# A change to a kernel

A Trainium2 kernel in Tile. Each change is traced through the code before it is run; then its result is given, and at the end why.

## The inputs

From the reference program:

~~~python
D_MODEL = 1024
BATCH = 1
SEQ = 256
DEPTH = 2
CHUNK = 64
D_POOL = D_MODEL // 4
POOL_WINDOWS = (2, 4, 8, 16)
N_POOL_GROUPS = len(POOL_WINDOWS)
POOL_GROUP = D_POOL // N_POOL_GROUPS
D_GMLP = 3 * D_MODEL // 8
GMLP_HEADS = 4
GMLP_HEAD_DIM = D_GMLP // GMLP_HEADS
GMLP_BLOCK = 128
D_CONV = D_MODEL - D_POOL - D_GMLP
CONV_WIDTH = 31
D_MIX = D_POOL + D_GMLP + D_CONV
D_IN = D_POOL + 2 * D_GMLP + 2 * D_CONV
D_FF = 2816
N_EXPERTS = 8
TOP_K = 2
D_FF_EXPERT = 3584
N_DENSE = (DEPTH + 1) // 2
N_MOE = DEPTH // 2
EPS = 1e-6
kernel_name = "hybrid_pool_gmlp_conv_moe_trunk"
_drawn_inputs = setup_inputs
def setup_inputs(seed: int = 0) -> dict:
    key = jax.random.key(seed)
    k = jax.random.split(key, 26)
    f32 = jnp.float32
    nrm = lambda kk, shape, s: jax.random.normal(kk, shape, f32) * s
    return {
        "x": nrm(k[0], (BATCH, SEQ, D_MODEL), 1.0),
        "norm1_g": 1.0 + nrm(k[1], (DEPTH, D_MODEL), 0.05),
        "w_in": nrm(k[2], (DEPTH, D_MODEL, D_IN), D_MODEL ** -0.5),
        "pool_w": nrm(k[3], (DEPTH, N_POOL_GROUPS, POOL_GROUP, POOL_GROUP), POOL_GROUP ** -0.5),
        "pool_scale": 1.0 + nrm(k[4], (DEPTH, D_POOL), 0.1),
        "gm_norm_g": 1.0 + nrm(k[5], (DEPTH, D_GMLP), 0.05),
        "gm_ws": nrm(k[6], (DEPTH, GMLP_HEADS, GMLP_BLOCK, GMLP_BLOCK), 0.5 * GMLP_BLOCK ** -0.5),
        "gm_b": 1.0 + nrm(k[7], (DEPTH, GMLP_HEADS, GMLP_BLOCK), 0.1),
        "conv_dw_w": nrm(k[8], (DEPTH, CONV_WIDTH, D_CONV), CONV_WIDTH ** -0.5),
        "conv_dw_b": nrm(k[9], (DEPTH, D_CONV), 0.02),
        "conv_ln_g": 1.0 + nrm(k[10], (DEPTH, D_CONV), 0.05),
        "conv_ln_b": nrm(k[11], (DEPTH, D_CONV), 0.02),
        "conv_pw_w": nrm(k[12], (DEPTH, D_CONV, D_CONV), D_CONV ** -0.5),
        "conv_pw_b": nrm(k[13], (DEPTH, D_CONV), 0.02),
        "w_out": nrm(k[14], (DEPTH, D_MIX, D_MODEL), D_MIX ** -0.5),
        "norm2_g": 1.0 + nrm(k[15], (DEPTH, D_MODEL), 0.05),
        "ffn_wg": nrm(k[16], (N_DENSE, D_MODEL, D_FF), D_MODEL ** -0.5),
        "ffn_wu": nrm(k[17], (N_DENSE, D_MODEL, D_FF), D_MODEL ** -0.5),
        "ffn_wd": nrm(k[18], (N_DENSE, D_FF, D_MODEL), D_FF ** -0.5),
        "moe_router": nrm(k[19], (N_MOE, D_MODEL, N_EXPERTS), D_MODEL ** -0.5),
        "moe_wg": nrm(k[20], (N_MOE, N_EXPERTS, D_MODEL, D_FF_EXPERT), D_MODEL ** -0.5),
        "moe_wu": nrm(k[21], (N_MOE, N_EXPERTS, D_MODEL, D_FF_EXPERT), D_MODEL ** -0.5),
        "moe_wd": nrm(k[22], (N_MOE, N_EXPERTS, D_FF_EXPERT, D_MODEL), D_FF_EXPERT ** -0.5),
        "final_g": 1.0 + nrm(k[23], (D_MODEL,), 0.05),
    }
def setup_inputs(seed=0):
    import zlib
    import numpy as np
    out = dict(_drawn_inputs(seed))
    spreads = {}
    factors = {}
    for name, (base, spread) in spreads.items():
        noise = np.random.default_rng([zlib.crc32(name.encode()), seed]).standard_normal(out[name].shape)
        drawn = base * np.exp(spread * noise) if base else spread * noise
        out[name] = __import__('jax').numpy.asarray(drawn.astype(out[name].dtype))
    for name, factor in factors.items():
        out[name] = (out[name] * factor).astype(out[name].dtype)
    return out
~~~

## The kernel

This version passes the check below. Parts that the changes do not touch are left out, as marked.

~~~python
from collections import deque
from contextlib import ExitStack
import numpy as np
import concourse.bass as bass
import concourse.tile as tile
from concourse import mybir
from concourse._compat import with_exitstack
F32 = mybir.dt.float32
F32R = mybir.dt.float32r
I32 = mybir.dt.int32
AF = mybir.ActivationFunctionType
ALU = mybir.AluOpType
AX = mybir.AxisListType
P = 128
D = 1024
S = 256
NT = 2
DEPTH = 2
KD = D // P
DC = 384
NCT = DC // P
HEADS = 4
HD = DC // HEADS
CW = 31
DPOOL = 256
DFF = 2816
NFC = DFF // 256
E = 8
DFE = 3584
NEC = DFE // 512
EPS = 1e-6
QW = 1024
WINDOWS = (2, 4, 8, 16)
HALO = 16
GROUPS = (("c0", 256), ("c1", 256), ("c2", 256), ("a", DPOOL), ("v", DC), ("u", DC))
LOOKAHEAD = 4
RAW = 2048
# ... lines 38 to 43 stand in the diff
FILL = [(11, 0), (4, 0), (1, 0), (21, 0), (0, 0), (0, 0), (18, 7), (0, 13), (0, 3), (11, 13), (1, 0), (0, 0), (0, 0), (0, 0), (3, 0), (6, 0), (99, 99)]
PC_DW = 0
PC_DWB = PC_DW + NCT * CW
PC_LNG = PC_DWB + NCT
PC_LNB = PC_LNG + NCT
PC_PWB = PC_LNB + NCT
PC_PS = PC_PWB + NCT
PC_GMB = PC_PS + 2
PC_N = PC_GMB + HEADS
CC_ID = 0
CC_TRI = CC_ID + P
CC_IOTA = CC_TRI + P
CC_LT = CC_IOTA + P
CC_N = CC_LT + E * E
CM_F = 0
CM_H = CM_F + 4 * P
CM_P = CM_H + 4 * HALO
CM_N = CM_P + 4 * HALO
class Stream:
    def __init__(self, load, split, chunks, slots):
        self.load, self.split = load, split
        self.pieces, self.units = [], []
        for ap, sizes, *more in chunks:
            whole = bool(more and more[0])
            per = more[1] if len(more) > 1 else max(1, RAW // max(sizes))
            at = 0
            for j in range(0, len(sizes), per):
                group = sizes[j:j + per]
                off = 0
                for n in group:
                    self.units.append((len(self.pieces), off, n, off + n == sum(group), whole))
                    off += n
                b, at0 = (ap, at) if len(ap.shape) == 2 else (ap[at // RAW], at % RAW)
                self.pieces.append(b[:, at0:at0 + off])
                at += off
        self.tiles, self.parts, self.slots = {}, {}, deque(slots)
        self.loaded = self.cut = self.used = self.freed = 0
    def mark(self):
        return dict(self.tiles), dict(self.parts), deque(self.slots), self.loaded, self.cut, self.used, self.freed
    def back(self, mark):
        tiles, parts, slots, self.loaded, self.cut, self.used, self.freed = mark
        self.tiles, self.parts, self.slots = dict(tiles), dict(parts), deque(slots)
    def loads(self, upto=None):
        while self.slots and self.loaded < min(len(self.pieces) if upto is None else upto, len(self.pieces)):
            self.tiles[self.loaded] = self.slots.popleft()
            self.load(self.tiles[self.loaded], self.pieces[self.loaded])
            self.loaded += 1
    def release(self, i):
        self.slots.append(self.tiles.pop(i))
        self.loads()
    def pump(self, ahead=LOOKAHEAD, pool=False):
        while self.cut < min(self.freed + ahead, len(self.units)):
            i, off, n, last, whole = self.units[self.cut]
            src = self.tiles[i][:, off:off + n]
            self.parts[self.cut] = src if whole else self.split(src, n, pool)
            self.cut += 1
            if last and not whole:
                self.release(i)
    def get(self):
        self.used += 1
        return self.parts.pop(self.used - 1)
    def done(self, pool=False):
        i, _, _, last, whole = self.units[self.freed]
        self.freed += 1
        if last and whole:
            self.release(i)
        self.pump(pool=pool)
@with_exitstack
def trunk_kernel(ctx, tc, x_in, w_in, w_out, ffn_gu, ffn_d, moe_g, moe_u, moe_d, router,
                 params, gains, gm_gain, gm_wsT, pool_w, conv_pw, consts, pool_m, out):
    nc = tc.nc
    PS = bass.MemoryType.PSUM
    con = ctx.enter_context(tc.tile_pool(name="con", bufs=1))
    raw = ctx.enter_context(tc.tile_pool(name="raw", bufs=1))
    spl = ctx.enter_context(tc.tile_pool(name="spl", bufs=LOOKAHEAD))
    acc = ctx.enter_context(tc.tile_pool(name="acc", bufs=4, space=PS))
    gup = ctx.enter_context(tc.tile_pool(name="gup", bufs=2, space=PS))
    tpp = ctx.enter_context(tc.tile_pool(name="tpp", bufs=2, space=PS))
    wk = ctx.enter_context(tc.tile_pool(name="wk", bufs=2))
    hp = ctx.enter_context(tc.tile_pool(name="hp", bufs=1))
    ctx.enter_context(tc.manual_schedule())
    V, A, G, T = nc.vector, nc.scalar, nc.gpsimd, nc.tensor
    ring = [raw.tile([P, RAW], F32, name="wraw%d" % i) for i in range(NRAW)]
    def load(w, src):
        nc.sync.dma_start(out=w[:, :src.shape[1]], in_=src)
    def split(src, n, pool):
        hi = spl.tile([P, QW], F32R, tag="whi", name="whi")
        lo = spl.tile([P, QW], F32R, tag="wlo", name="wlo")
        A.activation(hi[:, :n], src, AF.Copy)
        (G if pool else V).tensor_tensor(out=lo[:, :n], in0=src, in1=hi[:, :n], op=ALU.subtract)
        return hi, lo
    chunks = []
    for l in range(DEPTH):
        col = 0
        for _, width in GROUPS:
            n = QW // width * width
            chunks.append((w_in[l][:, col * KD:(col + width) * KD], [n] * (width * KD // n), False,
                           RAW // n if l or col > 256 else 1))
            col += width
        for i in range(2):
            chunks.append((w_out[l, i], [QW] * 4, i == 0))
        if l == 0:
            for c in range(NFC + 1):
                if c < NFC:
                    chunks.append((ffn_gu[c], [QW] * 4))
                if c:
# ... lines 150 to 163 stand in the diff
    A.dma_start(out=cst[:], in_=consts)
    ident = cst[:, CC_ID:CC_ID + P]
    tri = cst[:, CC_TRI:CC_TRI + P]
    iota1 = cst[:, CC_IOTA:CC_IOTA + P]
    x = con.tile([P, NT, D], F32, name="x")
    def load_x(t):
        for hf in range(2):
            nc.sync.dma_start(out=x[:, t, hf * 512:(hf + 1) * 512],
                              in_=x_in[t * P:(t + 1) * P, hf * 512:(hf + 1) * 512])
    par = con.tile([P, DEPTH, PC_N], F32, name="par")
    mh = con.tile([P, 1], F32, name="mh")
    V.memset(mh[:], -0.5)
    one = con.tile([P, 1], F32, name="one")
    V.memset(one[:], 1.0)
    ones = one[:].broadcast_to([P, P])
    rt = con.tile([P, KD, E], F32, name="rt")
    sel = con.tile([P, NT, E], F32, name="sel")
    gate = con.tile([P, NT, E], F32, name="gate")
    pos = con.tile([P, NT, E], F32, name="pos")
    def split_x(ps, hi, lo):
        A.activation(hi, ps, AF.Copy)
        V.tensor_tensor(out=lo, in0=ps, in1=hi, op=ALU.subtract)
    def mm3(ps, xh, xl, wh, wl, start, stop):
        T.matmul(ps, xh, wh, start=start, stop=False)
        T.matmul(ps, xh, wl, start=False, stop=False)
        T.matmul(ps, xl, wh, start=False, stop=stop)
    def mm_unit(ps, xh, xl, w, k0, n, width, last=KD, started=False):
        for kk in range(n):
            sl = slice(kk * width, (kk + 1) * width)
            k = k0 + kk
            mm3(ps, xh[:, k, :], xl[:, k, :], w[0][:, sl], w[1][:, sl],
                k == 0 and not started, k == last - 1)
    def rsqrt(dst, src, scalar1, op0):
        V.tensor_scalar(out=dst, in0=src, scalar1=scalar1, scalar2=EPS, op0=op0, op1=ALU.add)
        G.tensor_tensor(out=dst, in0=dst, in1=mh[:], op=ALU.pow)
    def gain(i):
        g = wk.tile([P, D], F32, tag="gain", name="gain", bufs=2)
        nc.sync.dma_start(out=g[:], in_=gains[i:i + 1, :].broadcast_to([P, D]))
        return g
    def transposes(src, n):
        ps = tpp.tile([P, 4, P], F32, tag="tp", name="tps")
        for j in range(n):
            T.transpose(ps[:, j, :], src[:, j * P:(j + 1) * P], ident)
        return ps
    def rms_start(t, hold=None):
        hs = hold[0][t] if hold else [wk.tile([P, 512], F32, tag="h", name="h", bufs=3) for _ in range(2)]
        return hs, wk.tile([P, 2], F32, tag="ss", name="ss"), hold and hold[1]
    def rms_half(t, hf, state, add=None):
        hs, ss, g = state
        sl = slice(hf * 512, (hf + 1) * 512)
        xs = x[:, t, sl]
        if add is not None:
            V.tensor_tensor(out=xs, in0=add[:], in1=xs, op=ALU.add)
        if g:
            V.tensor_tensor(out=hs[hf][:], in0=xs, in1=g[:, sl], op=ALU.mult)
        A.activation(add[:] if g else hs[hf][:], xs, AF.Square, scale=1.0 / 32.0, accum_out=ss[:, hf:hf + 1])
    def rms_root(state):
        ss = state[1]
        rsqrt(ss[:, 0:1], ss[:, 0:1], ss[:, 1:2], ALU.add)
    def rms_end(t, g, state):
        hs, ss, left = state
        if left:
            return hs, ss
        for hf in range(2):
            sl = slice(hf * 512, (hf + 1) * 512)
            V.scalar_tensor_tensor(out=hs[hf][:], in0=x[:, t, sl], scalar=ss[:, 0:1], in1=g[:, sl],
                                   op0=ALU.mult, op1=ALU.mult)
        return hs
    def rms(t, g, add=None, hold=None):
        state = rms_start(t, hold)
        for hf in range(2):
            rms_half(t, hf, state, add and add[hf])
        rms_root(state)
        return rms_end(t, g, state)
    def across(name, t, shape=(KD, P), dtype=F32R):
        return hp.tile([P, *shape], dtype, tag="%s%d" % (name, t), name=name)
    def flipper():
        hh, hl = [None] * NT, [None] * NT
        def put(t, hs):
            hh[t], hl[t] = across("hh", t), across("hl", t)
            for q in range(2):
                ps = transposes(hs[q], 4)
                split_x(ps[:], hh[t][:, 4 * q:4 * q + 4, :], hl[t][:, 4 * q:4 * q + 4, :])
        return hh, hl, put
# ... lines 248 to 265 left out
    def mixing(l, mx, hh, hl, second):
        pool = mx.pool
        tmp = lambda name: wk.tile([P, 512], F32, tag="h", name=name, bufs=3)
        small = lambda name: pool.tile([P, S], F32, tag="th", name=name, bufs=3)
        cb = pool.tile([P, NCT, CW - 1 + S], F32, name="cb")
        mix_f = pool.tile([P, NT, 4, P], F32, name="mixf")
        banks = [gup.tile([P, 2, S], F32, tag="gu", name="ps_conv") for _ in range(2)]
        sums = [banks[c % 2][:, c // 2, :] for c in range(NCT)]
        part = pool.tile([P, S], F32, name="part")
        waiting, side = [], []
        plan = iter(FILL)
        def fill():
            n, m = next(plan)
# ... lines 279 to 281 left out
            while n and any(q for _, q in waiting):
                c, q = max(((c, q) for c, q in waiting if q), key=lambda w: (w[0] % 2 != fill.last, len(w[1])))
                fill.last = c % 2
                q.pop(0)()
                n -= 1
        fill.last = None
        turn = [0]
        def done():
            W.done(pool=POOLED[min(turn[0], len(POOLED) - 1)] == "p")
            turn[0] += 1
# ... lines 292 to 309 left out
        def conv(c, n=0):
            rest = [lambda k=k: tap(c, k, n) for k in range(n, CW)]
            side.extend(lambda k=k: tap(c, k, n) for k in range(n))
            if n:
                side.append(lambda: waiting.append((c, rest)))
            else:
                waiting.append((c, rest))
# ... lines 317 to 329 left out
        pc = [acc.tile([P, 512], F32, tag="acc", name="ps_c") for _ in range(2)]
        us = [W.get() for _ in range(4)]
# ... lines 332 to 344 left out
        ps = acc.tile([P, 512], F32, tag="acc", name="ps_c")
        us = [W.get() for _ in range(2)]
# ... lines 347 to 358 left out
        pa = acc.tile([P, 512], F32, tag="acc", name="ps_a")
        us = [W.get() for _ in range(2)]
# ... lines 361 to 371 left out
        pv = [acc.tile([P, 512], F32, tag="acc", name="ps_v") for _ in range(NT)]
# ... lines 373 to 387 left out
        for t in range(NT):
            v = tmp("vn")[:, :DC]
            ss = pool.tile([P, 1], F32, tag="ssv", name="ssv", bufs=2)
# ... lines 391 to 394 left out
        pu = [acc.tile([P, 512], F32, tag="acc", name="ps_u") for _ in range(NT)]
        pz = [None] * NT
        for q in range(4):
# ... lines 398 to 401 left out
            if q == 0:
                fill()
                for t in range(NT):
                    v, ss = vn[t]
# ... lines 406 to 410 left out
                    pz[t] = acc.tile([P, 512], F32, tag="acc", name="ps_z")
# ... lines 412 to 423 left out
        po = [[acc.tile([P, 512], F32, tag="acc", name="ps_o") for _ in range(2)] for _ in range(NT)]
# ... lines 425 to 449 left out
        us = [W.get() for _ in range(4)]
# ... lines 451 to 454 left out
        ps = tpp.tile([P, 4, P], F32, tag="tp", name="ps_ct")
# ... lines 456 to 458 left out
    def conv_b(ps, mx, tmp):
        st = mx.pool.tile([P, 6], F32, tag="st", name="st", bufs=2)
        mv = mx.pool.tile([P, 2], F32, tag="mv", name="mv", bufs=2)
        pf = ps[:, :NCT, :].rearrange("p c s -> p (c s)")
        V.bn_stats(st[:], pf)
        V.bn_aggr(mv[:], st[:])
        V.tensor_scalar(out=mv[:, 1:2], in0=mv[:, 1:2], scalar1=EPS, scalar2=None, op0=ALU.add)
        G.tensor_tensor(out=mv[:, 1:2], in0=mv[:, 1:2], in1=mh[:], op=ALU.pow)
        xn = tmp("xn")[:, :DC]
        V.tensor_scalar(out=xn, in0=pf, scalar1=mv[:, 0:1], scalar2=mv[:, 1:2],
                        op0=ALU.subtract, op1=ALU.mult)
        return xn
    def conv_c(l, xn, tmp):
        ps = transposes(xn, NCT)
# ... lines 473 to 478 left out
        ps = tpp.tile([P, 4, P], F32, tag="tp", name="pps")
# ... lines 480 to 488 left out
    def pool_a(t, aS, cm, small):
        ps = tpp.tile([P, 512], F32, tag="tp", name="ps_m")
        for g in range(4):
            r, f = 64 * (g % 2), (g // 2) * P
            a = aS[t][:, g * 64:(g + 1) * 64]
            full, first, prev = (cm[:, m + g * n:m + (g + 1) * n]
# ... lines 495 to 504 left out
    def pool_b(l, t, dT, pbd, mix_f):
        ps = tpp.tile([P, 512], F32, tag="tp", name="ps_b")
        for c in range(2):
            T.matmul(ps[:, c * P:(c + 1) * P], pbd[:, c, :], dT[:, c * P:(c + 1) * P], start=True, stop=True)
        for c in range(2):
            sc = par[:, l, PC_PS + c:PC_PS + c + 1]
            A.activation(mix_f[:, t, c, :], ps[:, c * P:(c + 1) * P], AF.Copy, scale=sc)
    def ffn(ff, hh, hl, second, g_next):
        y = []
        def swish(gu):
            s = ff.tile([P, 256], F32, tag="silu", name="silu", bufs=4)
            A.activation(s[:], gu[:, :256], AF.Silu)
            V.tensor_tensor(out=s[:], in0=s[:], in1=gu[:, 256:], op=ALU.mult)
            return s
        def flip_act(s):
            ah = ff.tile([P, 2, P], F32R, tag="ah", name="ah", bufs=4)
            al = ff.tile([P, 2, P], F32R, tag="al", name="al", bufs=4)
            ps = transposes(s, 2)
            split_x(ps[:, :2, :], ah[:], al[:])
            return ah, al
        def down(c, t, j, a, u):
            for hf in range(2):
                sl = slice(hf * 512, (hf + 1) * 512)
                mm3(y[t][hf][:], a[0][:, j, :], a[1][:, j, :], u[0][:, sl], u[1][:, sl],
                    c == 0 and j == 0, c == NFC - 1 and j == 1)
        act = None
        for c in range(NFC):
            if c:
                gu = [gup.tile([P, 512], F32, tag="gu", name="ps_gu") for _ in range(NT)]
            else:
                gu = [acc.tile([P, 512], F32, tag="acc", name="ps_gu0") for _ in range(NT)]
            held = c in (0, NFC - 1)
            us = []
            for q in range(4):
                us.append(W.get())
                for t in range(1 if held else NT):
                    if c == 0 and q == 3:
                        second()
                    mm_unit(gu[t][:], hh[t], hl[t], us[q], 2 * q, 2, 512)
                if not held:
                    W.done()
                if c == 1 and q == 1:
                    act = [flip_act(s[t]) for t in range(NT)]
            if held:
                s0 = swish(gu[0])
                for q in range(4):
                    mm_unit(gu[1][:], hh[1], hl[1], us[q], 2 * q, 2, 512)
                    W.done()
                s = [s0, swish(gu[1])]
            else:
                s = [swish(gu[t]) for t in range(NT)]
            if c == 0:
                y += [[acc.tile([P, 512], F32, tag="acc", name="ffn_y") for _ in range(2)] for _ in range(NT)]
            if c == NFC - 1:
                break
            if act:
                for j in range(2):
                    u = W.get()
                    for t in range(NT):
                        down(c - 1, t, j, act[t], u)
                    W.done()
            if c:
                act = [flip_act(s[t]) for t in range(NT)]
        last = [flip_act(s[0])]
        us = [W.get() for _ in range(4)]
        def products(t, i):
            if i == 2 and t == 0:
                last.append(flip_act(s[1]))
            down(NFC - 2 + i // 2, t, i % 2, (act if i < 2 else last)[t], us[i])
        return products, y
    def boundary(products, ps, g, put, early, hold=None):
# ... lines 576 to 579 left out
        for i in range(4):
# ... lines 581 to 583 left out
            if i < 2:
                W.done(pool=i == 1)
            if early and i == 2:
                state = rms_start(1, hold)
                rms_half(1, 0, state, ps[1][0])
        if not early:
            state = rms_start(1, hold)
            rms_half(1, 0, state, ps[1][0])
        rms_half(1, 1, state, ps[1][1])
        rms_root(state)
        W.done()
        hs1 = rms_end(1, g, state)
        W.done()
        return hs0, hs1
    lt = cst[:, CC_LT:CC_LT + E * E].rearrange("p (a b) -> p a b", a=E)
    def logits(t, hh, hl, rts):
        ps = acc.tile([P, 512], F32, tag="acc", name="ps_r")
        for k in range(KD):
            T.matmul(ps[:, :2 * E], hh[t][:, k, :], rts[:, k, :], start=(k == 0), stop=False)
            T.matmul(ps[:, :2 * E], hl[t][:, k, :], rts[:, k, :], start=False, stop=(k == KD - 1))
        return ps
    def choose(t, ps, ss, mo):
        L = mo.tile([P, E], F32, tag="L", name="L", bufs=2)
        A.activation(L[:], ps[:, E:2 * E], AF.Copy)
        V.tensor_tensor(out=L[:], in0=ps[:, :E], in1=L[:], op=ALU.add)
        V.tensor_scalar(out=L[:], in0=L[:], scalar1=ss, scalar2=None, op0=ALU.mult)
        La = L[:].unsqueeze(2).broadcast_to([P, E, E])
        Lb = L[:].unsqueeze(1).broadcast_to([P, E, E])
        gt = mo.tile([P, E, E], F32, tag="gt", name="gt")
        eq = mo.tile([P, E, E], F32, tag="eq", name="eq")
        V.tensor_tensor(out=eq[:], in0=Lb, in1=La, op=ALU.is_equal)
        V.tensor_tensor(out=gt[:], in0=Lb, in1=La, op=ALU.is_gt)
        V.tensor_tensor(out=eq[:], in0=eq[:], in1=lt, op=ALU.mult)
        V.tensor_tensor(out=gt[:], in0=gt[:], in1=eq[:], op=ALU.add)
        rank = mo.tile([P, E], F32, tag="rank", name="rank", bufs=2)
        V.tensor_reduce(out=rank[:], in_=gt[:], axis=AX.X, op=ALU.add)
        V.tensor_scalar(out=sel[:, t, :], in0=rank[:], scalar1=2.0, scalar2=None, op0=ALU.is_lt)
        return L
    def places(t):
        ps = acc.tile([P, 512], F32, tag="acc", name="ps_p")
        T.matmul(ps[:, :E], tri, sel[:, t, :], start=True, stop=(t == 0))
        if t:
            T.matmul(ps[:, :E], ones, sel[:, 0, :], start=False, stop=True)
        V.scalar_tensor_tensor(out=pos[:, t, :], in0=ps[:, :E], scalar=1.0, in1=sel[:, t, :],
                               op0=ALU.add, op1=ALU.mult)
    def weigh_a(t, L, sv, vs):
        V.tensor_tensor(out=sv[:], in0=sel[:, t, :], in1=L[:], op=ALU.mult)
        V.tensor_reduce(out=vs[:], in_=sv[:], axis=AX.X, op=ALU.add)
        V.tensor_scalar(out=vs[:], in0=vs[:], scalar1=-0.5, scalar2=None, op0=ALU.mult)
    def weigh_b(t, L, sv, vs):
        A.activation(sv[:], L[:], AF.Tanh, bias=vs[:])
    def weigh_c(t, sv):
        V.tensor_scalar(out=sv[:], in0=sv[:], scalar1=0.5, scalar2=0.5, op0=ALU.mult, op1=ALU.add)
        V.tensor_tensor(out=gate[:, t, :], in0=sv[:], in1=sel[:, t, :], op=ALU.mult)
    def count(mo):
        ps = acc.tile([P, 512], F32, tag="acc", name="ps_n")
# ... lines 640 to 648 stand in the diff
        V.tensor_copy(mosti[:], most[:])
# ... lines 650 to 827 stand in the diff
                nc.sync.dma_start(out=out[t * P:(t + 1) * P, hf * 512:(hf + 1) * 512], in_=h[:])
    load_x(0)
    W.loads(1)
    g = gain(0)
    W.loads(2)
    load_x(1)
    mix_ctx = tc.tile_pool(name="mx0", bufs=1)
    mx = Mix()
    mx.pool = mix_ctx.__enter__()
    W.loads(4)
    small_loads(0, mx, 0)
    W.loads(6)
    small_loads(0, mx, 1)
    W.loads(NRAW)
    hh, hl, put = flipper()
    hs0 = rms(0, g)
    W.pump(1, pool=True)
    put(0, hs0)
    W.pump(2)
    state = rms_start(1)
    for hf in range(2):
        rms_half(1, hf, state)
    rms_root(state)
    W.pump(3)
    hs1 = rms_end(1, g, state)
    W.pump()
    gf = gain(DEPTH)
    products, ps = mixing(0, mx, hh, hl, lambda: put(1, hs1))
    hh, hl, put = flipper()
    hs0, hs1 = boundary(products, ps, gf, put, True)
    mix_ctx.__exit__(None, None, None)
    with tc.tile_pool(name="ff", bufs=2) as ff:
        g = gain(1)
        products, ps = ffn(ff, hh, hl, lambda: put(1, hs1), g)
        nc.sync.dma_start(out=rt[:], in_=router)
        hh, hl, put = flipper()
        hs0, hs1 = boundary(products, ps, g, put, False)
    mix_ctx = tc.tile_pool(name="mx1", bufs=1)
    mx = Mix()
    mx.pool = mix_ctx.__enter__()
    small_loads(1, mx, 0)
    small_loads(1, mx, 1)
    gf = gain(DEPTH + 1)
    products, ps = mixing(1, mx, hh, hl, lambda: put(1, hs1))
    mix_ctx.__exit__(None, None, None)
    mo = ctx.enter_context(tc.tile_pool(name="mo", bufs=1))
    tok = mo.tile([P, NT, D], F32, name="tok")
    hold = [[tok[:, t, hf * 512:(hf + 1) * 512] for hf in range(2)] for t in range(NT)], gf
    rts = mo.tile([P, KD, 2 * E], F32R, name="rts")
    split_x(rt[:], rts[:, :, :E], rts[:, :, E:])
    Ls, counts = [None] * NT, []
# ... lines 879 to 885 stand in the diff
        def scale(t):
            for h in hs[t]:
# ... lines 888 to 894 stand in the diff
        s = []
        for t in range(NT):
            ps = gup.tile([P, 512], F32, tag="gu", name="ps_gu0")
            for q in range(4):
                mm_unit(ps[:], hh[t], hl[t], us[q], 2 * q, 2, 512)
                if (t, q) in between:
                    f, *args = between[t, q]
                    f(*args)
                if t:
                    W.done(pool=q in (1, 2))
            s.append(wk.tile([P, 512], F32, tag="h", name="s", bufs=3))
            A.activation(s[t][:], ps[:], AF.Silu, scale=ss[t])
        return s
    def weighing():
        sv = [(mo.tile([P, E], F32, name="sv%d" % t), mo.tile([P, 1], F32, name="vs%d" % t)) for t in range(NT)]
        return [lambda: [weigh_a(t, Ls[t], *sv[t]) for t in range(NT)],
                lambda: [weigh_b(t, Ls[t], *sv[t]) for t in range(NT)],
                lambda: [weigh_c(t, sv[t][0]) for t in range(NT)]]
# ... lines 913 to 924 stand in the diff
def _blocks(w):
    *outer, p, n = w.shape
    return np.moveaxis(w.reshape(*outer, p, n // RAW, RAW), -2, -3)
def _consts():
    c = np.zeros((P, CC_N), np.float32)
    i = np.arange(P)
    c[:, CC_ID:CC_ID + P] = np.eye(P)
    c[:, CC_TRI:CC_TRI + P] = i[:, None] < i[None, :]
    c[:, CC_IOTA:CC_IOTA + P] = i[None, :] + 1
    a = np.arange(E)
    c[:, CC_LT:CC_LT + E * E] = (a[None, :] < a[:, None]).reshape(-1)
    return c
def _pool_matrices():
    c = np.zeros((P, CM_N), np.float32)
    i = np.arange(P)
    d = i[None, :] - i[:, None]
    for g, w in enumerate(WINDOWS):
# ... lines 942 to 948 left out
def _layout(i):
# ... lines 950 to 952 left out
    splits = np.split(a["w_in"], [DPOOL, DPOOL + DC, DPOOL + 2 * DC, DPOOL + 3 * DC], axis=2)
    parts = dict(zip(("a", "u", "v", "cv", "cg"), splits))
    for c in range(NCT):
        parts["c%d" % c] = np.concatenate([parts[n][:, :, c * P:(c + 1) * P] for n in ("cv", "cg")], axis=2)
    o["w_in"] = np.stack([np.concatenate(
        [_kxn(parts[n][l], KD).reshape(P, -1) for n, _ in GROUPS], axis=1) for l in range(DEPTH)])
    o["w_out"] = a["w_out"].reshape(DEPTH, KD, P, 2, 512).transpose(0, 2, 1, 3, 4)
    first = o["w_out"][:, :, :4].reshape(DEPTH, P, 2, 2, 2, 512).transpose(0, 1, 2, 4, 3, 5).reshape(DEPTH, P, -1)
    last = o["w_out"][:, :, 4:].transpose(0, 1, 3, 2, 4).reshape(DEPTH, P, -1)
    o["w_out"] = np.stack([_blocks(first), _blocks(last)], axis=1)
    g = a["ffn_wg"][0].reshape(KD, P, NFC, 1, 256)
    u = a["ffn_wu"][0].reshape(KD, P, NFC, 1, 256)
# ... lines 965 to 967 left out
    for n in ("moe_wg", "moe_wu"):
        o[n] = _blocks(a[n][0].reshape(E, KD, P, NEC, 512).transpose(0, 3, 2, 1, 4).reshape(E, NEC, P, 4096))
    o["moe_wd"] = _blocks(a["moe_wd"][0].reshape(E, NEC, 4, P, D).transpose(0, 1, 3, 2, 4).reshape(E, NEC, P, 4096))
    o["router"] = _kxn(a["moe_router"][0], KD)
    par = np.zeros((P, DEPTH, PC_N), np.float32)
    for l in range(DEPTH):
        par[:, l, PC_DW:PC_DWB] = a["conv_dw_w"][l].reshape(CW, NCT, P).transpose(2, 1, 0).reshape(P, -1)
        for n, c in (("conv_dw_b", PC_DWB), ("conv_ln_g", PC_LNG), ("conv_ln_b", PC_LNB), ("conv_pw_b", PC_PWB)):
            par[:, l, c:c + NCT] = a[n][l].reshape(NCT, P).T
        par[:, l, PC_PS:PC_PS + 2] = a["pool_scale"][l].reshape(2, P).T
        par[:, l, PC_GMB:PC_GMB + HEADS] = a["gm_b"][l].T
# ... lines 979 to 987 left out
def kernel(**inputs):
# ... lines 989 to 992 left out
    for name, a in _layout(inputs).items():
        arrays[f"in_{name}_dram"] = a
        args.append(nc.dram_tensor(f"in_{name}_dram", a.shape, mybir.dt.from_np(a.dtype), kind="ExternalInput").ap())
    args.append(nc.dram_tensor("out_0_dram", (S, D), F32, kind="ExternalOutput").ap())
# ... lines 997 to 1000 left out
~~~

## The check

Each version is built for the chip and then run in the instruction-level simulator with its race detector on. The run must end, and the outputs must be finite and agree with the reference within bounds. A version can fail by a data race, a semaphore race, a deadlock, NaN or inf, wrong values, a read of memory that it has not written, or a refusal by the build. The simulator fills memory that was never written with NaN and refuses most reads of bytes that still belong to an earlier tile. Tile gives a tile its slot at its first write; tiles of one tag take their slots in the order in which the code first writes them, while other ready work may be reordered; a deadlock over slots is found when the kernel is built.

## Change 1, to the kernel above

~~~diff
--- before.py
+++ after.py
@@ -38,6 +38,7 @@
 NRAW = 14
 HALF = 64
 QUARTER = 32
+CAP = HALF + QUARTER
 POOLED = 'vvvppppppvppvvvvppvvpp'
 ZQ = 3
 NSIDE = 12
@@ -150,14 +151,15 @@
                     chunks.append((ffn_d[c - 1], [QW] * 2))
     def expert_chunks(opening):
         ch = []
-        for e in range(E):
-            for c in range(NEC + 1):
-                end = e == E - 1 and c >= NEC - 1
-                per = 1 if end else 2
-                if c < NEC:
-                    ch += [(w[e, c], [QW] * 4, bool(e + c) or w is moe_u or not opening, per) for w in (moe_g, moe_u)]
-                if c:
-                    ch.append((moe_d[e, c - 1], [QW] * 3 + [512] * 2 if end and c == NEC else [QW] * 4, True, per))
+        last = E * NEC
+        for i in range(last + 1):
+            per = 1 if i >= last - 1 else 2
+            if i < last:
+                ch += [(w[i // NEC, i % NEC], [QW] * 4, bool(i) or w is moe_u or not opening, per)
+                       for w in (moe_g, moe_u)]
+            if i:
+                ch.append((moe_d[(i - 1) // NEC, (i - 1) % NEC], [QW] * 3 + [512] * 2 if i == last else [QW] * 4,
+                           True, per))
         return ch
     W = Stream(load, split, chunks + expert_chunks(True), ring)
     cst = con.tile([P, CC_N], F32, name="cst")
@@ -640,9 +642,7 @@
         for t in range(NT):
             T.matmul(ps[:, :E], ones, sel[:, t, :], start=(t == 0), stop=(t == NT - 1))
         many = mo.tile([P, E], I32, name="many")
-        over = mo.tile([P, E], F32, name="over")
-        V.tensor_scalar(out=over[:], in0=ps[:, :E], scalar1=HALF + QUARTER + 0.5, scalar2=None, op0=ALU.is_gt)
-        V.scalar_tensor_tensor(out=many[:], in0=ps[:, :E], scalar=HALF + 0.5, in1=over[:], op0=ALU.is_gt, op1=ALU.add)
+        V.tensor_scalar(out=many[:], in0=ps[:, :E], scalar1=HALF + 0.5, scalar2=None, op0=ALU.is_gt)
         most = mo.tile([P, 1], F32, name="most")
         V.tensor_reduce(out=most[:], in_=ps[:, :E], axis=AX.X, op=ALU.max)
         mosti = mo.tile([P, 1], I32, name="mosti")
@@ -650,178 +650,188 @@
         return many, mosti
     class Room:
         def __init__(self, mo):
-            self.mo = mo
             self.Sg = [mo.tile([P, NT, P], F32, name="Sg%d" % i) for i in range(2)]
-            self.ST = [mo.tile([P, NT, P], F32, name="ST%d" % i) for i in range(2)]
-            self.s = mo.tile([P, 512], F32, name="silu2")
-            self.ah = [mo.tile([P, 4, P], F32, name="eah%d" % i) for i in range(2)]
-            self.hx = mo.tile([P, 512], F32, name="hx")
-            self.xs = None
+            self.ST = [mo.tile([P, NT, P], F32R, name="ST%d" % i) for i in range(2)]
+            self.s = mo.tile([P, 3, P], F32, name="silu2")
+            self.ah = [mo.tile([P, 3, P], F32, name="eah%d" % i) for i in range(2)]
+            self.ys = None
         def take(self):
-            if self.xs is None:
+            if self.ys is None:
                 self.xs = [across("hh", i, dtype=F32) for i in range(2)]
-                self.ys = [across("hl", i, (512,), F32) for i in range(2)]
+                hl = [across("hl", i, (2, 512), F32) for i in range(2)]
+                self.ys = [h[:, 0, :] for h in hl]
+                self.hx = [h[:, 1, :] for h in hl] + [self.xs[0][:, q:q + 4, :].rearrange("p a b -> p (a b)") for q in (0, 4)]
                 for y in self.ys:
-                    V.memset(y[:], 0.0)
+                    V.memset(y, 0.0)
                 self.tp = [tpp.tile([P, 4, P], F32, tag="tp", name="ps_tp") for _ in range(2)]
                 self.gu = [gup.tile([P, 512], F32, tag="gu", name="ps_gu") for _ in range(2)]
-                self.y = [[acc.tile([P, 512], F32, tag="acc", name="ps_ye") for _ in range(2)] for _ in range(2)]
-    ENGINES = ((mybir.EngineType.PE, T), (mybir.EngineType.Activation, A), (mybir.EngineType.DVE, V),
-               (mybir.EngineType.SP, nc.sync))
+                self.gx, self.ux, self.y, self.yx = (acc.tile([P, 512], F32, tag="acc", name=name)
+                                                     for name in ("ps_gx", "ps_ux", "ps_y", "ps_yx"))
+                for b in (self.gx, self.ux, self.yx):
+                    V.memset(b[:, :256], 0.0)
     def experts(room, tok, W, gf, weighing=(), opening=None, counts=None):
         weighing = list(weighing)
         index = {}
         def reach(e):
-            if counts and e < E:
-                index[e] = {k: eng.value_load(counts[0][0:1, e:e + 1], min_val=0, max_val=2) for k, eng in ENGINES}
-        def places_of(e):
-            Sg = room.Sg[e % 2]
+            if counts:
+                index[e] = T.value_load(counts[0][0:1, e:e + 1])
+        def extra(e, do):
+            if counts:
+                with tc.If(index[e] > 0):
+                    do()
+            else:
+                do()
+        def gather(e):
+            Sg, ST = room.Sg[e % 2], room.ST[e % 2]
             for t in range(NT):
                 V.tensor_scalar(out=Sg[:, t, :], in0=iota1, scalar1=pos[:, t, e:e + 1],
                                 scalar2=None, op0=ALU.is_equal)
-        def gather(e, q):
-            Sg, xs, ps = room.Sg[e % 2], room.xs[e % 2], room.tp[1 - q]
-            for kk in range(4):
-                k = 4 * q + kk
-                for t in range(NT):
-                    T.matmul(ps[:, kk, :], tok[:, t, k * P:(k + 1) * P], Sg[:, t, :],
-                             start=(t == 0), stop=(t == NT - 1))
-            A.activation(xs[:, 4 * q:4 * q + 2, :], ps[:, :2, :], AF.Copy)
-            V.tensor_copy(xs[:, 4 * q + 2:4 * q + 4, :], ps[:, 2:, :])
-        def back(e):
-            ps = room.tp[1]
+            yield
+            xs = room.xs[e % 2]
+            for q in range(2):
+                ps = room.tp[q]
+                for kk in range(4):
+                    k = 4 * q + kk
+                    for t in range(NT):
+                        T.matmul(ps[:, kk, :], tok[:, t, k * P:(k + 1) * P], Sg[:, t, :],
+                                 start=(t == 0), stop=(t == NT - 1))
+                A.activation(xs[:, 4 * q:4 * q + 2, :], ps[:, :2, :], AF.Copy)
+                V.tensor_copy(xs[:, 4 * q + 2:4 * q + 4, :], ps[:, 2:, :])
+                yield
+            ps = room.tp[0]
             for t in range(NT):
-                T.transpose(ps[:, t, :], room.Sg[e % 2][:, t, :], ident)
-            A.activation(room.ST[e % 2][:], ps[:, :NT, :], AF.Copy)
-        def slots(part):
-            return slice(0, HALF) if part == 0 else slice(HALF + QUARTER * (part - 1), HALF + QUARTER * part)
-        def shape(part):
-            return (HALF, 256, 0) if part == 0 else (QUARTER, P, 256 + P * (part - 1))
-        def groups(ps, left, right, part, start, stop):
-            n, m, at = shape(part)
-            for r in range(P // n):
-                T.matmul(ps[n * r:n * (r + 1), at:at + m], left, right[:, m * r:m * (r + 1)],
-                         start=start and part == 0, stop=stop, skip_group_check=True)
-        def up(e, ps, parts, between=None):
+                T.transpose(ps[:, t, :], Sg[:, t, :], ident)
+            A.activation(ST[:], ps[:, :NT, :], AF.Copy)
+            reach(e)
+            yield
+        def wide(ps, at, left, right, start, stop):
+            for r in range(2):
+                T.matmul(ps[HALF * r:HALF * (r + 1), at:at + 256], left, right[:, 256 * r:256 * (r + 1)],
+                         start=start, stop=stop, skip_group_check=True)
+        def slim(ps, at, left, right, start, stop):
+            for r in range(4):
+                T.matmul(ps[QUARTER * r:QUARTER * (r + 1), at:at + P], left, right[:, P * r:P * (r + 1)],
+                         start=start, stop=stop, skip_group_check=True)
+        def up(e, us, ps, form, at):
             xs = room.xs[e % 2]
-            us = [W.get() for _ in range(4)]
-            for part in range(parts):
-                for k in range(KD):
-                    groups(ps, xs[:, k, slots(part)], us[k // 2][:, k % 2 * 512:(k % 2 + 1) * 512], part,
-                           k == 0, k == KD - 1)
-                    if part == parts - 1 and k % 2:
-                        W.done()
-                if between and part == 0:
-                    between()
-        def turned(ah, part, j):
-            return ah[:, j % 2, HALF * (j // 2):HALF * (j // 2 + 1)] if part == 0 else \
-                ah[:, part + 1, QUARTER * j:QUARTER * (j + 1)]
-        def down(c, ah, y, parts):
-            us = [W.get() for _ in range(4)]
-            for part in range(parts):
-                for j in range(4):
-                    for hf in range(2):
-                        groups(y[hf], turned(ah, part, j), us[j][:, hf * 512:(hf + 1) * 512], part,
-                               c == 0 and j == 0, False)
-                    if part == parts - 1:
-                        W.done()
-        def down_last(e, ah, y, parts):
-            end = e == E - 1
-            us = [W.get() for _ in range(4)]
-            for hf in range(2):
-                if hf and end:
-                    W.done()
-                    W.pump(2)
-                    us[3] = W.get()
-                for part in range(parts):
+            for k in range(KD):
+                form(ps, 0, xs[:, k, at], us[k // 2][:, k % 2 * 512:(k % 2 + 1) * 512], k == 0, k == KD - 1)
+        FIRST, LAST = slice(0, HALF), slice(HALF, HALF + QUARTER)
+        def silu(c):
+            s = room.s
+            A.activation(s[:, :2, :].rearrange("p a b -> p (a b)"), room.gu[0][:, :256], AF.Silu)
+            A.activation(s[:, 2, :], room.gx[:, :P], AF.Silu)
+        def times():
+            s = room.s
+            s0 = s[:, :2, :].rearrange("p a b -> p (a b)")
+            V.tensor_tensor(out=s0, in0=s0, in1=room.gu[1][:, :256], op=ALU.mult)
+            V.tensor_tensor(out=s[:, 2, :], in0=s[:, 2, :], in1=room.ux[:, :P], op=ALU.mult)
+        def turn(ah):
+            tp = room.tp[1]
+            for j in range(3):
+                T.transpose(tp[:, j, :], room.s[:, j, :], ident)
+            A.activation(ah[:, :1, :], tp[:, :1, :], AF.Copy)
+            V.tensor_copy(ah[:, 1:, :], tp[:, 1:3, :])
+        def down_first(c, ah, j, hf, w, stop):
+            wide(room.y, 256 * hf, ah[:, j % 2, HALF * (j // 2):HALF * (j // 2 + 1)], w,
+                 c + j + hf == 0, stop)
+        def down_last(c, ah, j, hf, w, stop):
+            slim(room.yx, P * hf, ah[:, 2, QUARTER * j:QUARTER * (j + 1)], w, c + j + hf == 0, stop)
+        def down(e, c, ah, us):
+            for part in range(2):
+                def do():
                     for j in range(4):
-                        w = us[j][:, hf * 512:(hf + 1) * 512] if j < 3 or not end else us[3][:]
-                        groups(y[hf], turned(ah, part, j), w, part, False, j == 3)
-                for part in range(parts):
-                    n, m, at = shape(part)
-                    for r in range(P // n):
-                        o, i = room.ys[hf][slots(part), m * r:m * (r + 1)], y[hf][n * r:n * (r + 1), at:at + m]
-                        if r % 2:
-                            A.activation(o, i, AF.Copy)
-                        else:
-                            V.tensor_copy(o, i)
-            for _ in range(4):
-                W.done()
-        def combine(e, hf, after=None):
+                        for hf in range(2):
+                            (down_last if part else down_first)(c, ah, j, hf, us[j][:, hf * 512:(hf + 1) * 512],
+                                                                c == NEC - 1 and j == 3)
+                extra(e, do) if part else do()
+        def cut_y(hf):
+            ys = room.ys[hf]
+            for slots, n, m, ps, at in ((FIRST, HALF, 256, room.y, 256 * hf), (LAST, QUARTER, P, room.yx, P * hf)):
+                for r in range(P // n):
+                    o, i = ys[slots, m * r:m * (r + 1)], ps[n * r:n * (r + 1), at:at + m]
+                    if r % 2:
+                        A.activation(o, i, AF.Copy)
+                    else:
+                        V.tensor_copy(o, i)
+            yh = wk.tile([P, 512], F32R, tag="h", name="yh", bufs=3)
+            yl = wk.tile([P, 512], F32R, tag="h", name="yl", bufs=3)
+            split_x(ys, yh[:], yl[:])
+            return yh, yl
+        def combine(e, hf, yh, yl, after=None):
             for t in range(NT):
                 ps = room.tp[t]
                 pf = ps[:].rearrange("p a b -> p (a b)")
-                T.matmul(pf, room.ST[e % 2][:, t, :], room.ys[hf][:], start=True, stop=True)
+                T.matmul(pf, room.ST[e % 2][:, t, :], yh[:], start=True, stop=False)
+                T.matmul(pf, room.ST[e % 2][:, t, :], yl[:], start=False, stop=True)
                 xs = x[:, t, hf * 512:(hf + 1) * 512]
                 V.scalar_tensor_tensor(out=xs, in0=pf, scalar=gate[:, t, e:e + 1], in1=xs,
                                        op0=ALU.mult, op1=ALU.add)
                 if after:
                     after(t, hf, ps)
-        def expert(e, parts, opened):
-            wide, y, s = 256 + P * (parts - 1), room.y[e % 2], room.s
-            turns = {}
-            def turn(c):
-                tp, ah = room.tp[c % 2], room.ah[c % 2]
-                for j in range(parts + 1):
-                    T.transpose(tp[:, j, :], s[:, j * P:(j + 1) * P], ident)
-                A.activation(ah[:, :1, :], tp[:, :1, :], AF.Copy)
-                V.tensor_copy(ah[:, 1:parts + 1, :], tp[:, 1:parts + 1, :])
+        coming = gather(0)
+        opened = opening(coming) if opening else None
+        room.take()
+        list(coming)
+        pend, late = None, 0
+        for e in range(E):
+            coming = gather(e + 1) if e + 1 < E else iter(())
             for c in range(NEC):
                 for i in range(2):
-                    if opened and c + i == 0:
+                    if opened and e + c + i == 0:
+                        for t in range(NT):
+                            wide(room.gu[0], 0, room.Sg[0][:, t, FIRST], opened[t], t == 0, t == NT - 1)
+                        for t in range(NT):
+                            slim(room.gx, 0, room.Sg[0][:, t, LAST], opened[t], t == 0, t == NT - 1)
+                        A.activation(room.s[:, :2, :].rearrange("p a b -> p (a b)"), room.gu[0][:, :256], AF.Copy)
+                        A.activation(room.s[:, 2, :], room.gx[:, :P], AF.Copy)
                         continue
-                    up(e, room.gu[i], parts, (lambda: turn(0)) if (c, i) == (1, 0) else None)
+                    us = [W.get() for _ in range(4)]
+                    up(e, us, room.gu[i], wide, FIRST)
+                    extra(e, lambda: up(e, us, (room.gx, room.ux)[i], slim, LAST))
+                    for _ in range(4):
+                        W.done()
                     if i == 0:
-                        A.activation(s[:, :wide], room.gu[0][:, :wide], AF.Silu)
-                V.tensor_tensor(out=s[:, :wide], in0=s[:, :wide], in1=room.gu[1][:, :wide], op=ALU.mult)
-                if c:
-                    down(c - 1, room.ah[(c - 1) % 2], y, parts)
-                    turn(c)
-                if c == 4 and e + 1 < E:
-                    places_of(e + 1)
+                        if c == 1 and e + c == 1:
+                            turn(room.ah[0])
+                        silu(c)
+                        if c == 1 and e:
+                            for hf in range(2):
+                                combine(e - 1, hf, *late[hf])
+                times()
+                if pend:
+                    us = [W.get() for _ in range(4)]
+                    down(*pend, us)
+                    for _ in range(4):
+                        W.done()
+                    if pend[1] == NEC - 1:
+                        late = [cut_y(hf) for hf in range(2)]
+                    turn(room.ah[c % 2])
+                if c > 1:
+                    next(coming, None)
                 if e == 0 and 1 < c < 2 + len(weighing):
                     weighing[c - 2]()
-            if e + 1 < E:
-                gather(e + 1, 0)
-            down_last(e, room.ah[(NEC - 1) % 2], y, parts)
-        def first():
-            places_of(0)
-        if opening:
-            opened = opening(first)
-        room.take()
-        if not opening:
-            first()
-        gather(0, 0)
-        reach(0)
-        reach(1)
-        gather(0, 1)
-        back(0)
-        if opening:
-            for part in range(3):
-                for t in range(NT):
-                    groups(room.gu[0], room.Sg[0][:, t, slots(part)], opened[t], part, t == 0, t == NT - 1)
-            A.activation(room.s[:], room.gu[0][:], AF.Copy)
-        for e in range(E):
-            if counts:
-                mark = W.mark()
-                for arm in tc.Switch(index[e], 3, hint="expert%d" % e if e else None):
-                    W.back(mark)
-                    expert(e, arm + 1, opening and e == 0)
-            else:
-                expert(e, 3, False)
-            if e + 1 < E:
-                if counts:
-                    tc.switch_hint(index[e + 1], 3, "expert%d" % (e + 1))
-                gather(e + 1, 1)
-                back(e + 1)
-                reach(e + 2)
-                for hf in range(2):
-                    combine(e, hf)
-        ss = [wk.tile([P, 2], F32, tag="ss", name="ss") for _ in range(NT)]
-        flat = [t[:].rearrange("p a b -> p (a b)") for t in room.ah]
-        states = [((room.s, room.hx), ss[0], None), ((flat[0], flat[1]), ss[1], None)]
+                pend = (e, c, room.ah[c % 2])
+        e, c, ah = pend
+        W.pump(5)
+        us = [W.get() for _ in range(3)]
+        for part, form in enumerate((down_first, down_last)):
+            def do():
+                for j in range(3):
+                    for hf in range(2):
+                        form(c, ah, j, hf, us[j][:, hf * 512:(hf + 1) * 512], False)
+            extra(e, do) if part else do()
+        late = []
         for hf in range(2):
-            combine(E - 1, hf, lambda t, hf, ps: rms_half(t, hf, states[t]))
+            u = W.get()
+            down_first(c, ah, 3, hf, u, True)
+            extra(e, lambda: down_last(c, ah, 3, hf, u, True))
+            late.append(cut_y(hf))
+        for _ in range(5):
+            W.done()
+        states = [(room.hx[2 * t:2 * t + 2], wk.tile([P, 2], F32, tag="ss", name="ss"), None) for t in range(NT)]
+        for hf in range(2):
+            combine(e, hf, *late[hf], lambda t, hf, ps: rms_half(t, hf, states[t]))
         for t in range(NT):
             rms_root(states[t])
             for hf, h in enumerate(rms_end(t, gf, states[t])):
@@ -879,7 +889,7 @@
     hh, hl, put = flipper()
     (hs0, ss0), (hs1, ss1) = boundary(products, ps, gf, lambda t, hs: put(t, hs[0]), True, hold=hold)
     gf = gain(2 * DEPTH)
-    def opening(first):
+    def opening(coming):
         hs, ss = (hs0, hs1), (ss0[:, 0:1], ss1[:, 0:1])
         def route(t):
             Ls[t] = choose(t, logits(t, hh, hl, rts), ss[t], mo)
@@ -888,7 +898,7 @@
                 A.activation(h[:], h[:], AF.Copy, scale=ss[t])
         def counted():
             counts.extend(count(mo))
-            first()
+            next(coming)
         between = {(0, 0): (put, 1, hs1), (0, 1): (scale, 0), (0, 2): (route, 0), (0, 3): (route, 1),
                    (1, 0): (scale, 1), (1, 1): (places, 0), (1, 2): (places, 1), (1, 3): (counted,)}
         us = [W.get() for _ in range(4)]
@@ -913,12 +923,13 @@
     room = Room(mo)
     experts(room, tok, W, gf, weighing(), opening, counts)
     over = nc.values_load(counts[1][0:1, 0:1], min_val=0, max_val=S)
-    with tc.If(over > P):
-        V.tensor_scalar(out=pos[:], in0=pos[:], scalar1=-float(P), scalar2=None, op0=ALU.add)
-        W2 = Stream(load, split, expert_chunks(False), W.slots)
-        W2.loads()
-        W2.pump()
-        experts(room, tok, W2, gf)
+    for least in (CAP, 2 * CAP):
+        with tc.If(over > least):
+            V.tensor_scalar(out=pos[:], in0=pos[:], scalar1=-float(CAP), scalar2=None, op0=ALU.add)
+            W2 = Stream(load, split, expert_chunks(False), ring)
+            W2.loads()
+            W2.pump()
+            experts(room, tok, W2, gf)
 def _kxn(w, kt):
     k, n = w.shape
     return w.reshape(kt, P, n).transpose(1, 0, 2)
~~~

### Trace

1. Hunks in order.
   - `CAP = HALF + QUARTER` = 96 is new.
   - `expert_chunks` flattens e and c into one index. The down chunk now follows the next gate/up pair, even across experts.
   - `count` makes `many` a 0/1 flag for more than 64 tokens.
   - `Room`: `ST` becomes F32R, `s` and `ah` become three blocks, and `hx` aliases the `hl` and `xs[0]` tiles. The four `acc` banks become `gx`, `ux`, `y`, `yx`.
   - `experts`: `Switch` becomes PE-only `tc.If`. `gather` becomes a generator. `cut_y` makes `yh`, `yl` in tag "h" of `wk`, and `combine` runs one chunk later with two F32R products.
   - `opening` takes `coming`. The tail adds a two-step overflow loop on `ring`.

2. Stream order against gets. For i=0 the chunks are g0, u0. For i=1 they are g1, u1, d0. The loop at e=0, c=0 gets u0 (g0 went to `opening`), and at c=1 gets g1, u1, then `down(0)`. At e=1, c=0, i=7 yields g, u, then `moe_d[0, 6]`, and `pend` is (0, 6). At the end i=56 yields three 1024 units and two 512 units, matching three gets, then `u = W.get()` twice. `W.pump(5)` cuts exactly five units. Gets and dones balance at four per chunk, and five at the end.

3. PSUM banks. `acc` has four buffers for four tiles, `gup` two, `tpp` two: eight banks. `take()` comes after `opening`, whose accumulators are finished by then.

4. Do two column halves in bank `y` clear each other? `wide` starts only at `c + j + hf == 0`. It starts once per row pair: r=0 covers partitions 0–63, r=1 covers 64–127. The Trainium skill's PSUM page states that a first matmul clears its bank over the quadrants it writes, and that a later matmul without the flag overwrites where the bit is clear. So hf=1 at j=0 overwrites columns 256–511, then accumulates. `yx` works alike with 32-row strips. This is sound.

5. Skipped `If`: are `gx`, `ux`, `yx` unwritten? `V.memset(b[:, :256], 0.0)` covers them. `silu` reads `gx[:, :P]`, `times` reads `ux[:, :P]`, and `cut_y` reads `yx` columns 0–255. After a skip the contents are zero or an earlier finite value. With at most 64 tokens, columns 64–95 of `Sg` are zero, so those rows of `ST` are zero and contribute nothing. The rows 96–127 of `ys` come from `V.memset(y, 0.0)`.

6. `gather` trips. The generator yields four times: places, two halves, then `ST` and `reach`. The calls `next(coming, None)` at c=2..6 give five chances, so `reach(e+1)` runs before e+1 begins. For e=0, `counted` takes the first yield after extending `counts`, and `list(coming)` the rest. `index[0]` exists before its first use.

7. `ah` hand-off. At e=0, c=1, `turn(room.ah[0])` runs before `silu` overwrites `s`; then `down(0, 0, ah[0])`, then `turn(ah[1])`. At a border, c=6 leaves `ah[0]`; at the next c=0, `down` reads `ah[0]` and only then `turn(ah[0])` rewrites it.

8. Space: `hl` is (2, 512) F32, 4096 bytes, equal to the former (8, 128) F32R tile. `ah` and `s` shrink and `hx` no longer takes a tile. No growth is seen there.

9. Slots of tag "h". `cut_y` writes `yh = wk.tile([P, 512], F32R, tag="h", name="yh", bufs=3)` and then `yl` in the same tag. `late = [cut_y(hf) for hf in range(2)]` makes four tiles: yh0, yl0, yh1, yl1. Are all four live together? Their readers are the matmuls in `combine`, called from `if c == 1 and e:`, one chunk later. The tag has three slots. The two `opened` tiles have been read at e=0, c=0 and can be freed, so at e=1, c=0 the slots go to yh0, yl0, yh1. The first write of yl1 needs yh0 to be released.

10. Who releases yh0? Its last accessor is `T.matmul(pf, room.ST[e % 2][:, t, :], yh[:], start=True, stop=False)` for hf=0, t=1, in `combine(0, 0, ...)` at e=1, c=1. The first write of yl1 is the vector `tensor_tensor` of `split_x(ys, yh[:], yl[:])`, at e=1, c=0. Is there a path by which the matmul can go first while the vector queue stands at yl1?
   - After `late`, `turn(room.ah[0])` transposes into `tp[1]`. PE can do this: `s` was finished by `times()`.
   - Its reader on vector is `V.tensor_copy(ah[:, 1:, :], tp[:, 1:3, :])`, queued behind the yl1 write.
   - PE then runs `up` of c=1 into `gu[0]` and the conditional `gx`. Neither needs vector work behind yl1.
   - `combine` hf=0, t=0 writes `room.tp[0]` and can run.
   - `combine` hf=0, t=1 writes `room.tp[1]`, which must wait for that vector copy.

11. The ring is therefore: yl1 write → release of yh0 → hf=0, t=1 matmul → `tp[1]` read by `V.tensor_copy` in `turn` → that copy stands behind the yl1 write. The Trainium skill says the vector queue is strict FIFO, so once this order is issued nothing breaks it.

12. Could a reordering rescue it, with the copy and the matmuls placed before the yl1 write? The body is under `ctx.enter_context(tc.manual_schedule())`, which names the code's own order. In addition, `extra(e, lambda: up(e, us, ...))` opens a `tc.If` between the yl1 write at c=0 and `combine` at c=1, so the combine matmuls lie beyond a conditional block scheduled as a unit. The yl1 write would have to be carried past it. Even past it, the write still has the vector copy behind it in the code's own order. The ring is met for every data draw, since neither count nor branch alters the number of "h" tiles.

13. The tail repeats the demand: `late.append(cut_y(hf))` twice before any `combine`. There the vector copy of `turn` precedes both cuts, so PE could run the hf=0 products without it. Only the slot wait against code order remains. The loop's ring comes earlier anyway.

14. Remaining places. The `hx` alias of `xs[0]` is written after expert 7, which uses `xs[1]`; expert 6's reads are over. In the overflow, `ring` is wholly free after the last `W.done`. The shift by 96 matches the slots served. `T.value_load` without bounds feeds a PE register, and the `If` bodies hold only PE matmuls; whether the builder accepts that is not shown.

15. Weighing: numerics, PSUM flags, stream order and skipped branches trace clean. The certain fault is four tiles of a three-slot tag written before the first is consumed, closed into a cycle through `tp[1]` and the vector queue. The forecast is a slot deadlock reported while the kernel is built, ahead of any value comparison.

Verdict before the run: it deadlocks (chance of passing: 6 in 100).

### Result

The version deadlocked.

~~~text
DeadlockException: Deadlock detected!
Tile yl_4715 (needed by I-4717, InstTensorTensor from kernel.py::187) is waiting for a slot of tag 'h' of pool 'wk' (bufs=3); all of that tag's slots are held by yh_4704, yh_4714, yl_4705.
If the tiles on a line above must be live at the same time, raise bufs= for their tag or give some of them another tag.
  line 1008, in kernel: with tile.TileContext(nc) as tc:
~~~

## Trying a fix

Steps 9 to 11 found this fault. The message matches them: `yl_4715` is the fourth tile, `yh_4704`, `yl_4705` and `yh_4714` hold the three slots of tag 'h'. Room for one more 2 KiB tile is needed; `Room`, which shrank, can hold it for both uses of `cut_y`.

~~~diff
--- before.py
+++ after.py
@@ -655,4 +655,5 @@
             self.s = mo.tile([P, 3, P], F32, name="silu2")
             self.ah = [mo.tile([P, 3, P], F32, name="eah%d" % i) for i in range(2)]
+            self.yl = mo.tile([P, 512], F32R, name="yl1")
             self.ys = None
         def take(self):
@@ -756,5 +757,5 @@
                         V.tensor_copy(o, i)
             yh = wk.tile([P, 512], F32R, tag="h", name="yh", bufs=3)
-            yl = wk.tile([P, 512], F32R, tag="h", name="yl", bufs=3)
+            yl = room.yl if hf else wk.tile([P, 512], F32R, tag="h", name="yl", bufs=3)
             split_x(ys, yh[:], yl[:])
             return yh, yl
~~~

Only three 'h' tiles now live between the cuts and `combine`; the low part of half 1 has its own tile, rewritten after the previous expert's `combine`. The tail gets the same cure. `Room` lost about 3.5 KiB per partition in `s`, `ah` and `hx`, so 2 KiB more should fit. What remains is a second fault hidden by the failed build, in the PE-only `If` bodies, the aliases or the overflow passes, which the trace found sound. Chance of passing: 73 in 100.

The patched version passed the check.

The run confirms that one more 2 KiB tile fits and that the build and the check then pass; the patched version was not run on a chip. The patch cures the fault, keeps both F32R products and the later `combine`, and gives up only that space. The forecast's "which the trace found sound" is false for the PE-only `If` bodies: step 14 left their acceptance open.

## Why change 1 failed

The rule, from Tile's slot handling: a tag with three slots cannot hold a fourth tile whose first write comes before anything can release one of the three. Before the change, `combine` read `room.ys[hf][:]` directly, from tiles held for the whole pass, so the step from `y` to the product took no slot of a rotating tag.

On a chip. The build stops while the instructions are being ordered, so no program exists and nothing reaches a chip.

The trace in hindsight. Step 9 gives the count of tiles against slots, and steps 10 and 11 supply the ring through `tp[1]`, which the printed code supports. Step 4 quotes only half of the PSUM page's rule: a matmul without the flag overwrites where the bit is clear and accumulates where it is set. Its conclusion stands, because the first matmul has cleared the bits of columns 256–511. In step 2, `W.pump(5)` adds only the fifth unit, since `W.done` has already kept four cut ahead.

Step 12 rested partly on a guess: what `manual_schedule` fixes is not printed. The build did stop at the slot wait that the step predicted. Step 13's second demand at the tail is real, and the repaired `cut_y` serves it too.

The doubt in step 14 about `T.value_load` without bounds and `If` bodies holding only PE matmuls is settled for the check: the patched version keeps both and passes.

To carry over. When a change moves the readers of pooled tiles to a later loop trip, count the tiles of that tag written before the last reader of the oldest one against `bufs`, then check whether that last reader waits on work queued behind the write that lacks a slot.
